# A change to a kernel

A Trainium2 kernel in raw Bass. Each change is traced through the code before it is run; then its result is given, and at the end why.

## The inputs

From the reference program:

~~~python
D_MODEL = 1024
BATCH = 1
SEQ = 256
DEPTH = 1
DN_HEADS = 4
DN_HEAD_DIM = 128
DN_WIDTH = DN_HEADS * DN_HEAD_DIM
DN_CONV = 4
DN_CHUNK = 64
MB_HEADS = 8
MB_HEAD_DIM = 64
MB_WIDTH = MB_HEADS * MB_HEAD_DIM
MB_BLOCK = 256
MB_TOPK = 3
MB_QCHUNK = 32
N_BRANCH = 2
IN_COLS = 4 * DN_WIDTH + 2 * DN_HEADS + 4 * MB_WIDTH + N_BRANCH * D_MODEL
NORM_EPS = 1e-6
LRU_W = 256
LRU_BLOCKS = 4
LRU_BLOCK_W = LRU_W // LRU_BLOCKS
LRU_C = 8.0
CONV_W = 4
MLSTM_HEADS = 4
MLSTM_HEAD_DIM = 64
MLSTM_W = MLSTM_HEADS * MLSTM_HEAD_DIM
MLSTM_CHUNK = 64
SB_HEADS = 4
SB_HEAD_DIM = 64
SB_W = SB_HEADS * SB_HEAD_DIM
SB_BLOCK = 128
FF = ((8 * D_MODEL // 3 + 255) // 256) * 256
EPS = 1e-6
SPLIT_SIZES = (LRU_W, LRU_W, 2 * MLSTM_W, MLSTM_W, MLSTM_W, MLSTM_HEADS, MLSTM_HEADS,
               SB_W, SB_W, SB_W, D_MODEL, D_MODEL, D_MODEL)
IN_COLS_2 = sum(SPLIT_SIZES)
GRID_W = 64
N_MEM = 256
HEAD_DIM = 64
NA_HEADS = 6
NA_WIDTH = NA_HEADS * HEAD_DIM
NA_WIN_ROWS = 8
NA_WIN_COLS = 16
def setup_inputs(seed=0):
    out = dict(first_inputs(seed))
    for name, value in second_inputs(seed + 1).items():
        if name != "x":
            out[name + "_2"] = value
    for name, value in third_inputs(seed + 2).items():
        if name != "x":
            out[name + "_3"] = value
    return out
def setup_inputs(seed=0):
    import zlib
    import numpy as np
    out = dict(_drawn_inputs(seed))
    spreads = {}
    factors = {'g_pre': 3.109,
     'g_post': 3.6,
     'dn_norm_g': 3.835,
     'norm_mix_g_2': 2.998,
     'lru_ba_2': 8.0,
     'lru_bx_2': 8.0,
     'mlstm_ig_b_2': 31.297,
     'norm_mix_g_3': 3.825,
     'norm_mem_g_3': 26.001,
     'na_rpb_3': 35.48,
     'rw_mu_w_3': 33.098,
     'rw_w2_3': 8.598,
     'rw_a0_3': 3.324,
     'rw_k_k_3': 43.4,
     'rw_k_a_3': 4.801,
     'rw_ln_g_3': 45.096,
     'rw_ln_b_3': 43.984,
     'norm_ffn_g_3': 23.167,
     'norm_final_g_3': 8.112,
     'norm_ffn_g_2': 5.696}
    for name, (base, spread) in spreads.items():
        noise = np.random.default_rng([zlib.crc32(name.encode()), seed]).standard_normal(out[name].shape)
        drawn = base * np.exp(spread * noise) if base else spread * noise
        out[name] = jnp.asarray(drawn.astype(out[name].dtype))
    for name, factor in factors.items():
        out[name] = (out[name] * factor).astype(out[name].dtype)
    return out
~~~

## The kernel

This version passes the check below. Parts that the changes do not touch are left out, as marked.

~~~python
from collections import Counter
from contextlib import ExitStack
import concourse.bass as bass
from concourse import mybir
import numpy as np
F32 = mybir.dt.float32
ALU = mybir.AluOpType
ACT = mybir.ActivationFunctionType
AX_X = mybir.AxisListType.X
P = 128
S = 256
TT = S // P
D = 1024
DC = D // P
BANK = 512
TILE = 512
# ... lines 17 to 34 left out
EXP, CAP, EFF = 16, 2 * S // 16, 2 * D
# ... lines 36 to 97 left out
class Chain:
    def __init__(self, engine, sem):
        self.engine, self.sem, self.n = engine, sem, 0
# ... lines 101 to 104 left out
class Chip:
    def __init__(self, nc, ctx, ins):
        self.nc, self.ins = nc, ins
        def sb(name, *shape):
            return ctx.enter_context(nc.sbuf_tensor(name, [P, *shape], F32))
# ... lines 110 to 118 left out
        self.hT = sb("hT", DC, S)
# ... lines 120 to 127 left out
        self.ps = ctx.enter_context(nc.psum_tensor("ps", [P, 8, BANK], F32))
        def sem(name):
            return ctx.enter_context(nc.semaphore(name))
# ... lines 131 to 136 left out
        self.psum_free = [sem(f"psum_free{u}") for u in range(2)]
        self.tiles = [0] * RING
        self.copied = [0] * 2
# ... lines 140 to 144 left out
        self.loads = sem("loads")
# ... lines 146 to 153 left out
        self.earlier = dict(self.stages)
        return self.block
    def wait_finished(self, engine, *names):
        for name in names:
            if self.earlier[name]:
                engine.wait_ge(self.finished[name], self.earlier[name])
# ... lines 160 to 183 left out
class Scratch:
    def __init__(self, k, first_slot=2):
        self.k, self.at, self.end = k, first_slot * SLOT, RING * SLOT
# ... lines 187 to 196 left out
    for slot, before, dst, src in loads:
        sp.wait_ge(k.tile_done[slot], before + 1)
        sp.dma_start(dst, src).then_inc(k.w_landed[slot], 16)
def each_tile(engine, n, first_slot, body, skip=0):
    if n // 2 > skip // 2:
        with engine.Fori(skip // 2, n // 2) as i:
            for u in range(2):
                body(i, u, (first_slot + u) % 2)
    if n % 2 and skip < n:
        body(n // 2, 0, first_slot)
class Stream:
    def __init__(self, k, parts, chunks=DC):
        self.k, self.parts, self.chunks = k, parts, chunks
        for part in parts:
            n = part["tiles"]
            first = k.next_slot
            part["first_slot"] = first
            part["start"], part["copied"] = list(k.tiles), list(k.copied)
            for slot, m in ((first, (n + 1) // 2), (1 - first, n // 2)):
                k.tiles[slot] += m
                k.copied[slot] += m
            k.next_slot = (first + n) % 2
        early = 2
        for part in parts:
            part["skip"] = min(early, part["tiles"])
            assert part["skip"] in (0, 2, part["tiles"])
            early -= part["skip"]
# ... lines 224 to 226 left out
    def ahead(self):
        loads = []
        for part in self.parts:
            for n in range(part["skip"]):
                slot = (part["first_slot"] + n) % 2
                loads.append((slot, part["start"][slot] + n // 2, *self.tile(part, n, slot)))
        return loads
def project(k, hT, stream, narrow=None, vector=None, between=None, sync=None, gpsimd=None, ahead=()):
# ... lines 235 to 247 left out
    def _(sp):
# ... lines 249 to 251 left out
        for n, part in enumerate(stream.parts):
# ... lines 253 to 257 left out
            each_tile(sp, part["tiles"], part["first_slot"], load, skip=part["skip"])
        issue(k, sp, ahead)
    @block.tensor
    def _(pe):
        k.wait_finished(pe, "vector", "scalar", "gpsimd")
        for index, part in enumerate(stream.parts):
            if narrow and index == 1:
                w, out, n, landed = narrow
                pe.wait_ge(k.late_landed, landed)
                for t in range(TT):
                    for c in range(chunks):
                        last = nc.tensor.matmul(k.ps[:, 4, t * n:(t + 1) * n], hT[:, c, t * P:(t + 1) * P], w[:, c, :],
# ... lines 270 to 273 left out
            src = part.get("src", hT)
            def multiply(i, u, slot):
                wt = k.ring[:, slot * SLOT:(slot + 1) * SLOT].rearrange("p (c n) -> p c n", n=TILE)
                pe.wait_ge(k.w_landed[slot], i * 16 + 16 * (part["start"][slot] + 1))
                pe.wait_ge(k.psum_free[slot], i + (part["copied"][slot] + 1))
# ... lines 279 to 290 left out
            each_tile(pe, part["tiles"], part["first_slot"], multiply)
# ... lines 292 to 294 left out
    def _(act):
        k.wait_finished(act, "tensor", "vector", "gpsimd")
        for index, part in enumerate(stream.parts):
# ... lines 298 to 302 left out
            def copy(i, u, slot):
# ... lines 304 to 307 left out
                last.then_inc(k.psum_free[slot], 1)
            each_tile(act, part["tiles"], part["first_slot"], copy)
# ... lines 310 to 324 left out
def wait_copied(k, dve, part):
    first, n = part["first_slot"], part["tiles"]
    for slot, m in ((first, (n + 1) // 2), (1 - first, n // 2)):
        if m:
            dve.wait_ge(k.psum_free[slot], part["copied"][slot] + 1 + m)
# ... lines 330 to 347 left out
def tok_part(k, w, col, width, tiles, rows, at, func=ACT.Copy):
    return {"w": columns(w, col, width), "width": width, "tiles": tiles, "channel_major": False,
            "out": to_tok(k, rows, at, width), "func": func}
def gate_part(k, w, col, tiles, gate, chunk=0):
    def out(n, b):
        return gate[:, bass.ds(n * (TILE // P) + (chunk + 2 * b), 2), :]
    return {"w": columns(w, col, TILE), "width": TILE, "tiles": tiles, "channel_major": True, "out": out, "func": ACT.Sigmoid}
class Merge:
    STEPS = {"branch_read": 12, "branch_done": 10, "merged": 4, "out_done": 3, "stats_ready": 2, "added": 4, "normed": 2, "turned": 4, "hT_act": 2, "hT_dve": 2}
    def __init__(self, k, name, branches, w_out, slots=(0, 1, 2, 3, 4), earlier=None, order=None):
        self.order = order or [(p, b) for p in range(DC // 2) for b in range(len(branches))]
        self.branches, self.loads, self.out = branches, [], []
        for n, br in enumerate(branches):
            slot = slots[n]
            at = slot * SLOT + br.get("at", 0)
            br["weights"] = k.ring[:, at:at + br["chunks"] * D].rearrange("p (c n) -> p c n", n=D)
            br["slot"], br["before"] = slot, None if "landed" in br else k.claim(slot)
            self.loads.append((slot, br["before"], br["weights"], br["w"].rearrange("(c p) n -> p c n", p=P)))
        for half in range(2):
            slot = slots[len(branches) + half]
            before = k.claim(slot)
            self.out.append((slot, before))
            self.loads.append((slot, before, k.slot(slot, D), w_out[half * TILE:(half + 1) * TILE, :].rearrange("(c p) n -> p c n", p=P)))
        self.rows = k.xs
        self.mixed = k.xn[:, :, :].rearrange("p t n -> p (t n)").rearrange("p (c s) -> p c s", s=S)
        self.before = self.STEPS if earlier else Counter()
        m = earlier
        self.branch_done, self.branch_read, self.merged, self.out_done = \
            (m.branch_done, m.branch_read, m.merged, m.out_done) if m else [k.sem(f"{name}_{what}") for what in ("branch_done", "branch_read", "merged", "out_done")]
        self.stats_ready, self.added, self.normed = (m.stats_ready, m.added, m.normed) if m else [k.sem(f"{name}_{what}") for what in ("stats_ready", "added", "normed")]
        self.turned, self.hT_act, self.hT_dve = (m.turned, m.hT_act, m.hT_dve) if m else [k.sem(f"{name}_{what}") for what in ("turned", "hT_act", "hT_dve")]
# ... lines 379 to 406 left out
def merge_branches(k, dve, m):
    nc = k.nc
    done = 0
    for i, (p, b) in enumerate(m.order):
        br = m.branches[b]
        pair = slice(2 * p, 2 * p + 2)
# ... lines 413 to 418 left out
        gate = br["gate"][:, pair, :]
        if b == 0:
            nc.vector.tensor_tensor(m.mixed[:, pair, :], sums, gate, ALU.mult).then_inc(m.branch_read, 1)
            continue
        nc.vector.tensor_tensor(gate, sums, gate, ALU.mult).then_inc(m.branch_read, 1)
        dve.wait_ge(m.branch_read, m.before["branch_read"] + i + 1)
        add = nc.vector.tensor_tensor(m.mixed[:, pair, :], m.mixed[:, pair, :], gate, ALU.add)
# ... lines 426 to 429 left out
def output_product(k, pe, m, t, h, c):
    if (t, h) == (0, 0) and c % 2 == 0:
        pe.wait_ge(m.merged, m.before["merged"] + c // 2 + 1)
    slot, before = m.out[c // 4]
    if (t, h) == (0, 0) and c % 4 == 0:
        pe.wait_ge(k.w_landed[slot], 16 * (before + 1))
    product = k.nc.tensor.matmul(k.ps[:, 4 + 2 * t + h, :], m.mixed[:, c, t * P:(t + 1) * P], k.slot(slot, D)[:, c % 4, h * BANK:(h + 1) * BANK],
                                 start=c == 0, stop=c == DC - 1)
    if (t, h) == (1, 1) and c % 4 == 3:
        product.then_inc(k.tile_done[slot], 1)
    elif c == DC - 1:
        product.then_inc(m.out_done, 1)
# ... lines 442 to 447 left out
def turned_scalar(k, act, m, t, gain):
    act.wait_ge(m.turned, m.before["turned"] + 2 * t + 1)
    for c in range(DC // 2):
        last = k.nc.scalar.activation(k.hT[:, c, t * P:(t + 1) * P], k.ps[:, 4 + 2 * t, c * P:(c + 1) * P], ACT.Copy, scale=gain(c))
    last.then_inc(m.hT_act, 1)
def turned_vector(k, dve, m, t, gain):
    dve.wait_ge(m.turned, m.before["turned"] + 2 * t + 2)
    for c in range(DC // 2, DC):
        last = k.nc.vector.tensor_scalar(k.hT[:, c, t * P:(t + 1) * P], k.ps[:, 5 + 2 * t, (c - DC // 2) * P:(c - DC // 2 + 1) * P], gain(c), None, ALU.mult)
    last.then_inc(m.hT_dve, 1)
class MergeStats:
    def __init__(self, k):
        self.sums, self.half, self.root, self.rstd = [k.stat[:, 8 * n:8 * n + 8] for n in range(4)]
# ... lines 461 to 464 left out
def first_merge(k, m, tiles, ahead):
    nc = k.nc
    st = MergeStats(k)
    gate, gain = k.tok[:, 1536:1536 + D], k.tok[:, 2560:2560 + D]
    junk = m.branches[1]["gate"][:, :, :].rearrange("p c s -> p (c s)").rearrange("p (t n) -> p t n", t=TT)
# ... lines 470 to 477 left out
    def _(sp):
        k.wait_finished(sp, "tensor", "vector", "scalar", "gpsimd")
        sp.dma_start(gate, k.ins["b_ada"][:, 2 * D:3 * D].partition_broadcast(P).rearrange("p a n -> p (a n)")).then_inc(gain_landed, 16)
# ... lines 481 to 486 left out
    def _(pe):
# ... lines 488 to 502 left out
        def project_rows(tile, bank, t, chunks):
            for c in chunks:
                last = nc.tensor.matmul(k.ps[:, bank, 0:tile["width"]], k.hT[:, c, t * P:(t + 1) * P], k.slot(tile["slot"], TILE)[:, c, 0:tile["width"]],
# ... lines 506 to 522 left out
    def _(dve):
# ... lines 524 to 526 left out
        k.vchain(nc.vector.tensor_tensor(gate, gate, k.ps[:, 4:6, :].rearrange("p b n -> p (b n)"), ALU.add))
        nc.vector.tensor_tensor(gain, gain, gate, ALU.mult).then_inc(row_read, 1)
# ... lines 529 to 543 left out
    def _(act):
# ... lines 545 to 568 left out
        for t in range(TT):
# ... lines 570 to 579 left out
            nc.scalar.activation(rows[:, t, S:2 * S], k.ps[:, 2 * t + 1, 0:S], ACT.Sigmoid)
# ... lines 581 to 599 left out
def convolve(k, dve, first, chunks, weights, dst):
    nc = k.nc
    for tap in range(4):
        for c in range(chunks):
            src = k.chan[:, first + c, PAD - 3 + tap:PAD - 3 + tap + S]
            if tap == 0:
                last = nc.vector.tensor_scalar(dst[:, c, 0:S], src, weights(tap, c), None, ALU.mult)
            else:
                last = nc.vector.scalar_tensor_tensor(out=dst[:, c, 0:S], in0=src, scalar=weights(tap, c),
                                                      in1=dst[:, c, 0:S], op0=ALU.mult, op1=ALU.add)
# ... lines 610 to 617 stand in the diff
            slot = k.next_slot
            k.next_slot = 1 - slot
            before = k.claim(slot)
# ... lines 621 to 626 stand in the diff
            w = k.slot(slot, TILE)
            for n in range(TILE // P):
                unit = 2 * i + n // 2
# ... lines 630 to 636 stand in the diff
                    elif c == DC - 1 and n == 3:
                        product.then_inc(k.tile_done[slot], 1)
                    yield
    def copy(self, k, act, unit):
        slot, before, gate = self.tiles[unit // 2]
        if unit % 2 == 0:
            act.wait_ge(self.done, unit // 2 + 1)
# ... lines 644 to 650 stand in the diff
    def diagonal(bank, at, lhs, rhs, g):
        for m in range(4):
            for q in (low, high):
                last = nc.tensor.matmul(k.ps[q, bank, at + m * 64:at + (m + 1) * 64], lhs[q, 4 * g + m, :], rhs[q, 4 * g + m, :], start=True, stop=True)
        return last
    for n in range(1, 6):
        before = 4 * (n - 1)
        for g in range(2):
            if n > 1:
                pe.wait_ge(k.inverse_updates, before - 2 + g + 1)
# ... lines 661 to 667 left out
    before = 4 * 5
# ... lines 669 to 684 left out
    def sums(bank, at=0):
        return k.ps[:, bank, at:at + 256].rearrange("p (m n) -> p m n", m=4)
    for n in range(1, 6):
        before = 4 * (n - 1)
# ... lines 689 to 695 left out
    before = 4 * 5
# ... lines 697 to 705 left out
def matrices(ap):
    def f(n, m=None):
        a = ap[:, n * P:(n + (m or 1)) * P]
        return a if m is None else a.rearrange("p (m n) -> p m n", m=m)
# ... lines 710 to 740 left out
def head(k, x, ahead):
# ... lines 742 to 808 left out
    def _(act):
        k.wait_finished(act, "tensor", "vector", "gpsimd")
        for u in range(2):
            act.sem_inc(k.psum_free[u], 1)
# ... lines 813 to 828 left out
        for c in (2, 3, 6, 7):
            act.wait_ge(k.products, X_TURNED + c // 2 + 1)
            act.wait_ge(k.vectors, MOD[c // 4])
            nc.scalar.activation(k.hT[:, c, :], chunk(c), ACT.Identity, bias=shift(c), scale=scale(c))
        k.finish(act, "scalar")
    @block.vector
    def _(dve):
# ... lines 836 to 841 left out
        for half in range(2):
# ... lines 843 to 854 left out
            for c in (4 * half, 4 * half + 1):
                dve.wait_ge(k.products, X_TURNED + c // 2 + 1)
                nc.vector.tensor_scalar(k.hT[:, c, :], chunk(c), scale(c), shift(c), ALU.mult, ALU.add)
        k.finish(dve, "vector")
    k.advance(pools=1, products=DC // 2 + 3, vectors=1 + TT + 4, activations=2 + MOD_TILES // 2)
class FirstScratch(Scratch):
    def __init__(self, k):
        super().__init__(k)
        n8 = 8 * P
        self.qkv = self.take(12 * S).rearrange("p (c s) -> p c s", s=S)
        self.norms = self.take(8 * S)
        self.tok = self.take(2 * TT * 512)
        self.k_tok, self.v_tok = [self.tok[:, n * n8:(n + 1) * n8].rearrange("p (m n) -> p m n", m=8) for n in range(2)]
        self.A_at = self.take(2 * n8)
        self.A, self.A_t = matrices(self.A_at[:, 0:n8]), matrices(self.A_at[:, n8:2 * n8])
        self.U, self.X, self.Y, self.qk, self.u_new = [matrices(self.take(n8)) for _ in range(5)]
        self.vb, self.kb = matrices(self.norms[:, 0:n8]), matrices(self.norms[:, n8:2 * n8])
        self.kd = matrices(self.take(4 * P))
        self.gain = self.take(P)
        self.beta, self.g, self.g_neg, self.G, self.eG, self.eGr, self.t1, self.t2 = [k.stat[:, 8 * n:8 * n + 8] for n in range(8)]
        self.ea, self.G_neg = k.stat[:, 64:68], k.stat[:, 72:80]
def delta_inputs(k, s, parts):
# ... lines 877 to 947 left out
    def softplus_and_beta(act):
# ... lines 949 to 952 left out
        nc.scalar.activation(th(s.beta), k.small[:, :, 0:4], ACT.Sigmoid).then_inc(k.activations, 1)
# ... lines 954 to 1027 left out
def delta_and_attention(k, s, fill, qT, kT, v, scale, mask, gate, out, yT, ahead):
# ... lines 1029 to 1062 left out
    turned, copied, mixed, finished = [k.sem(f"moba_{what}") for what in ("turned", "copied", "mixed", "finished")]
    y_turned, zeroed = k.sem("first_y_turned"), k.sem("delta_zeroed")
    block = k.next_stage()
    @block.sync
    def _(sp):
        k.wait_finished(sp, "tensor", "vector", "scalar", "gpsimd")
        issue(k, sp, fill.loads[2:])
        issue(k, sp, ahead)
    @block.gpsimd
    def _(pool):
        k.wait_finished(pool, "tensor", "vector", "scalar")
        nc.gpsimd.memset(Y(0, 8)[high, :, 0:64], 0.0).then_inc(zeroed, 1)
# ... lines 1075 to 1085 stand in the diff
        spend(10)
        pe.wait_ge(triangles, 1)
        invert_tensor(k, pe, spend, d_t, a21_t, d_x, d_y, d_u)
        spend(3)
        pe.wait_ge(whole_done, 2)
        pe.wait_ge(zeroed, 1)
        for n in range(8):
            nc.tensor.matmul(k.ps[:, 4 + n // 4, (n % 4) * P:(n % 4 + 1) * P], Y(n), vb(n), start=True, stop=True)
            if n == 3:
                for h in range(4):
                    last = nc.tensor.matmul(k.ps[:, 6, h * P:(h + 1) * P], kb(4 + h), Y(4 + h), start=True, stop=True)
# ... lines 1097 to 1142 left out
        def mix(u):
            pe.wait_ge(copied, u + 1)
# ... lines 1145 to 1186 left out
    def _(dve):
# ... lines 1188 to 1228 left out
        def finish(u):
# ... lines 1230 to 1232 left out
            nc.vector.tensor_tensor(by_parity(y_mb, u), by_parity(y_mb, u), by_parity(gate, u), ALU.mult).then_inc(finished, 1)
# ... lines 1234 to 1258 left out
    def _(act):
# ... lines 1260 to 1263 left out
        def copy(u):
# ... lines 1265 to 1267 left out
            nc.scalar.copy(probs_t[u], k.ps[:, b:b + n // BANK, :].rearrange("p b n -> p (b n)")).then_inc(copied, 1)
# ... lines 1269 to 1292 left out
def first_layer(k, x):
# ... lines 1294 to 1304 left out
    fill = GateFill(k, "first_gates", [(w[0, :, 4104 + n * TILE:4104 + (n + 1) * TILE], k.gates(2, n // 2)[:, n % 2 * 4:n % 2 * 4 + 4, :]) for n in range(4)])
    s = FirstScratch(k)
    beside, counts = delta_inputs(k, s, (*stream.parts[0:3], stream.parts[5]))
    project(k, k.hT, stream, narrow=(k.narrow_w[:, 0:64].rearrange("p (c n) -> p c n", n=8), k.small[:, :, 0:8], 8, 16 * LATE), ahead=fill.loads[0:2], **beside)
    k.advance(**counts)
    m = Merge(k, "first", [
        {"rows": lambda c: k.chan[:, c, PAD:PAD + S], "w": k.ins["w_proj_dn"][0], "chunks": 4, "gate": k.gates(2, 0)},
        {"rows": lambda c: k.chan[:, 4 + c, PAD:PAD + S], "w": k.ins["w_proj_mb"][0], "chunks": 4, "gate": k.gates(2, 1)},
# ... lines 1313 to 1318 left out
    tiles = second_layer_first_tiles(k)
# ... lines 1320 to 1327 left out
class SecondScratch(Scratch):
    def __init__(self, k):
        super().__init__(k, first_slot=3)
        self.qk = self.take(4 * S).rearrange("p (c s) -> p c s", s=S)
        self.xa = self.take(2 * S).rearrange("p (c s) -> p c s", s=S)
        self.gates_w = self.take(2 * 2 * P).rearrange("p (w c n) -> p w c n", w=2, c=2)
        self.lru = [self.take(2 * S).rearrange("p (c s) -> p c s", s=S) for _ in range(5)]
        self.diag = self.take(8 * P).rearrange("p (m n) -> p m n", n=P)
        self.w_s = [self.take(4 * (t + 1) * P).rearrange("p (h n) -> p h n", h=4) for t in range(TT)]
        self.w_t = [self.take(4 * (t + 1) * P).rearrange("p (j h q) -> p j h q", j=t + 1, h=4) for t in range(TT)]
        self.z, self.mag_z = [self.take(4 * (S + P)).rearrange("p (h n) -> p h n", h=4) for _ in range(2)]
        self.sp = k.xs[:, :, :].rearrange("p t n -> p (t n)")[:, 0:4 * (S + P)].rearrange("p (h n) -> p h n", h=4)
        self.f, self.mag, self.i, self.b, self.rows = [k.stat[:, 8 * n:8 * n + 8] for n in range(5)]
        self.rate, self.lru_mag = k.stat[:, 64:66], k.stat[:, 66:68]
def lru_and_weights(k, s, parts, out):
# ... lines 1343 to 1349 left out
    SOFTPLUS, GATES, DECAYS, ROOT, GELU = [a0 + n for n in (1, 2, 3, 4, 5)]
# ... lines 1351 to 1383 left out
    def gates(act):
        act.wait_ge(k.products, GATE_SUMS)
        for c in range(2):
            nc.scalar.activation(r[:, c, :], k.ps[:, 6, c * S:(c + 1) * S], ACT.Sigmoid, bias=k.col("lru_ba_2", c))
            last = nc.scalar.activation(i[:, c, :], k.ps[:, 7, c * S:(c + 1) * S], ACT.Sigmoid, bias=k.col("lru_bx_2", c))
# ... lines 1389 to 1446 left out
def memory_and_sticks(k, s, fill, out, yT, m):
# ... lines 1448 to 1460 left out
    def pair(g):
# ... lines 1462 to 1464 left out
    turned, copied, mixed, finished = [k.sem(f"mlstm_{what}") for what in ("turned", "copied", "mixed", "finished")]
    z_done, z_read, kept, summed, inside, summed_up = [k.sem(f"sticks_{what}") for what in ("z_done", "z_read", "kept", "summed", "inside", "summed_up")]
    passed, exps, sticks_done, y_copied, y_turned = [k.sem(f"sticks_{what}") for what in ("passed", "exps", "done", "y_copied", "y_turned")]
    block = k.next_stage()
    @block.sync
    def _(sp):
        k.wait_finished(sp, "tensor", "vector", "scalar", "gpsimd")
        issue(k, sp, m.loads[2:3])
        sp.dma_start(*m.loads[1][2:]).then_inc(m.branches[1]["landed"], 16)
        issue(k, sp, fill.loads[2:])
# ... lines 1475 to 1485 stand in the diff
                half = slice(64 * (h % 2), 64 * (h % 2) + 64)
                last = nc.tensor.matmul(k.ps[:, score_bank[t] + h % 2, h // 2 * S:h // 2 * S + keys], qk[half, h // 2, t * P:(t + 1) * P],
                                        qk[half, 2 + h // 2, 0:keys], start=True, stop=True)
            last.then_inc(scored, 1)
        def turn_weights(t):
            pe.wait_ge(weights, t + 1)
            for j in range(t + 1):
                for h in range(4):
                    last = nc.tensor.transpose(k.ps[:, turned_bank[t] + j, h * P:(h + 1) * P], w_s[t][:, h, j * P:(j + 1) * P], k.const("ident"))
            last.then_inc(turned, 1)
        def mix(t):
            pe.wait_ge(copied, t + 1)
# ... lines 1498 to 1539 left out
        pe.wait_ge(copied, 2)
# ... lines 1541 to 1561 left out
    def _(dve):
# ... lines 1563 to 1588 left out
        def read_sticks(g):
            dve.wait_ge(z_done, g + 1)
            k.vchain(nc.vector.tensor_scalar(z[:, pair(g)], k.ps[:, 4 + 2 * g:6 + 2 * g, 0:W], SB_D ** -0.5, None, ALU.mult))
            softplus_vector(k, dve, z[:, pair(g)], mag[:, pair(g)]).then_inc(z_read, 1)
        def keep(g):
            dve.wait_ge(kept, g + 1)
            k.vchain(nc.vector.scalar_tensor_tensor(out=sp_[:, pair(g)], in0=z[:, pair(g)], scalar=0.0, in1=mag[:, pair(g)], op0=ALU.max, op1=ALU.add))
            nc.vector.tensor_tensor(sp_[:, pair(g), 0:P], sp_[:, pair(g), 0:P], over(k.const("upper_strict"), 2), ALU.mult)
            nc.vector.tensor_tensor(sp_[:, pair(g), S:W], sp_[:, pair(g), S:W], over(k.const("upper_strict"), 2), ALU.mult).then_inc(inside, 1)
        def pass_on(g):
            dve.wait_ge(summed, g + 1)
            k.vchain(nc.vector.tensor_tensor(z[:, pair(g)], z[:, pair(g)], k.ps[:, 4 + 2 * g:6 + 2 * g, 0:W], ALU.subtract))
            nc.vector.tensor_tensor(z[:, pair(g), 0:P], z[:, pair(g), 0:P], over(k.const("neg_not_upper_strict"), 2), ALU.add)
            nc.vector.tensor_tensor(z[:, pair(g), S:W], z[:, pair(g), S:W], over(k.const("neg_not_upper_strict"), 2), ALU.add).then_inc(passed, 1)
# ... lines 1603 to 1619 left out
    def _(act):
# ... lines 1621 to 1625 left out
        def copy(t):
            act.wait_ge(turned, t + 1)
            nc.scalar.copy(w_t[t].rearrange("p j h q -> p (j h q)"), k.ps[:, turned_bank[t]:turned_bank[t] + t + 1, :].rearrange("p b n -> p (b n)")).then_inc(copied, 1)
        def softplus(g):
            act.wait_ge(z_read, g + 1)
            softplus_scalar(k, mag[:, pair(g)]).then_inc(kept, 1)
        def exponential(g):
            act.wait_ge(passed, g + 1)
            nc.scalar.activation(z[:, pair(g)], z[:, pair(g)], ACT.Exp).then_inc(exps, 1)
# ... lines 1635 to 1661 left out
def second_merge_and_ffn(k, m, dst, stream, early, ahead):
    nc = k.nc
    st = MergeStats(k)
    junk = m.branches[1]["gate"][:, :, :].rearrange("p c s -> p (c s)").rearrange("p (t n) -> p t n", t=TT)
    gain_of = lambda c: k.col("norm_ffn_g_2", c)
    part, = stream.parts
    n_tiles, first, start, free = part["tiles"], part["first_slot"], part["start"], part["copied"]
# ... lines 1669 to 1702 left out
    def turned_copied(engine, n):
        engine.wait_ge(k.psum_free[slot_of(n)], free[slot_of(n)] + n // 2 + 2)
    def raw(n, g, kh):
        return ffn_slot(k, slot_of(n))[:, g, kh * half_dc:(kh + 1) * half_dc, :]
    def tokens(t, kh):
        return k.hT[:, kh * half_dc:(kh + 1) * half_dc, t * P:(t + 1) * P]
# ... lines 1709 to 1802 left out
    def _(act):
# ... lines 1804 to 1807 left out
        def turned_copy(n):
            act.wait_ge(turned, n + 1)
            nc.scalar.copy(dst[:, 2 * S * n:2 * S * (n + 1)], k.ps[:, turn_bank(n), :]).then_inc(k.psum_free[slot_of(n)], 1)
# ... lines 1811 to 1895 left out
class FfnOut:
    def __init__(self, k):
        self.tiles, self.loads = [], []
        for slot, first, n in ((2, 0, 4), (3, 4, 4), (4, 8, 4), (5, 12, 4), (0, 16, 4), (1, 20, 2)):
            before = k.claim(slot)
            self.tiles.append((slot, before, first, n))
            w = k.ins["w_ffn_out_2"][0][first * P:(first + n) * P, :].rearrange("(c p) n -> p c n", p=P)
            self.loads.append((slot, before, k.slot(slot, D)[:, 0:n, :], w))
        self.early, self.late = self.loads[0:4], self.loads[4:6]
        self.out_done, self.added, self.scaled, self.stats_ready, self.twice_ready, self.weighed = [
            k.sem(f"ffn_{what}") for what in ("out_done", "added", "scaled", "stats_ready", "twice_ready", "weighed")]
        self.normed, self.turned, self.hT_act, self.hT_dve = [k.sem(f"ffn_{what}") for what in ("normed", "turned", "hT_act", "hT_dve")]
        self.gain_landed = k.sem("ffn_gain_landed")
        self.before = Counter()
        self.rows = k.xn
# ... lines 1911 to 1918 left out
def ffn_out(k, f, act_t, first, ahead):
# ... lines 1920 to 1936 left out
    def _(pe):
        k.wait_finished(pe, "vector", "scalar", "gpsimd")
        def product(t, h, c, order):
# ... lines 1940 to 1945 left out
        for c in order:
            for h in range(2):
                last = product(0, h, c, order)
# ... lines 1949 to 1951 left out
        for c in order[0:16]:
            for h in range(2):
                last = product(1, h, c, order)
# ... lines 1955 to 1957 left out
        for c in order[16:22]:
            last = product(1, 0, c, order)
        last.then_inc(f.out_done, 1)
        for c in order[16:22]:
            if c == order[18]:
                turn_normed(k, pe, f, 0)
            last = product(1, 1, c, order)
            if c in (11, 15):
                last.then_inc(k.tile_done[f.tile_of(c)[0]], 1)
        def project_rows(bank, t, chunks):
            for c in chunks:
                last = nc.tensor.matmul(k.ps[:, bank, 0:first["width"]], k.hT[:, c, t * P:(t + 1) * P], k.slot(first["slot"], TILE)[:, c, 0:first["width"]],
# ... lines 1970 to 2050 left out
def second_layer(k, stream):
    nc, w = k.nc, k.ins["w_in_2"]
    s = SecondScratch(k)
    fill = GateFill(k, "second_gates", [(w[0, :, 2312 + n * TILE:2312 + (n + 1) * TILE], k.gates(3, n // 2)[:, n % 2 * 4:n % 2 * 4 + 4, :]) for n in range(2, 6)])
    beside, counts = lru_and_weights(k, s, stream.parts[0:2], k.chan[:, 0:2, PAD:PAD + S])
    project(k, k.hT, stream, ahead=fill.loads[0:2], **beside)
    k.advance(**counts)
    names = ("w_out_lru_2", "w_out_mlstm_2", "w_out_sb_2")
    m = Merge(k, "second", [{"rows": lambda c, n=n: k.chan[:, (0, 4, 6)[n] + c, PAD:PAD + S], "w": k.ins[name][0], "chunks": 2,
                             "gate": k.gates(3, n), **({"at": 2 * D, "landed": k.sem("second_b_landed")} if n == 1 else {})} for n, name in enumerate(names)],
# ... lines 2061 to 2081 left out
class RwkvScratch:
    def __init__(self, k):
        n6 = 6 * S
        first = 2 * SLOT
        def chans(n):
            return k.ring[:, first + n * n6:first + (n + 1) * n6].rearrange("p (d s) -> p d s", s=S)
        self.r, self.kt, self.v, self.b, self.a, self.w_log, self.L, self.prod = [chans(n) for n in range(8)]
        at = first + 8 * n6
        self.tmp = k.ring[:, at:at + 10 * S].rearrange("p (c s) -> p c s", s=S)
        at += 10 * S
        self.lora = k.ring[:, at:at + 2 * RW_W].rearrange("p (d n) -> p d n", d=2)
        at += 2 * RW_W
        self.lat = k.ring[:, at:at + 2 * S].rearrange("p (d s) -> p d s", d=2)
        at += 2 * S
        self.lat_g = k.ring[:, at:at + S]
        assert at + S <= RING * SLOT
        self.g_w = k.lora_g[:, :]
        self.decay_c = k.stat[:, 0:24].rearrange("p (d j) -> p d j", j=4)
        self.rk = k.stat[:, 24:48]
        W = RW_M * 64
        def squares(ap):
            return ap.rearrange("p (m n) -> p m n", n=64)
        self.A_t, self.X, self.Y, self.U, self.ak = [squares(k.ring[:, n * W:(n + 1) * W]) for n in range(5)]
        at = first + 5 * n6
        self.rb = squares(k.ring[:, at:at + W])
        self.rkm = squares(k.chan[:, 6:16, :].rearrange("p c s -> p (c s)")[:, 0:W])
        at += W
        self.tokens = [k.ring[:, at + n * TT * 768:at + (n + 1) * TT * 768].rearrange("p (d n) -> p d n", n=P) for n in range(4)]
        assert 5 * W <= first and at + 4 * TT * 768 <= RING * SLOT
        self.XA = k.ring[:, first + n6:first + 2 * n6].rearrange("p (d n) -> p d n", n=P)
        self.XW, self.Z, self.W1 = [squares(k.ring[:, first + (2 + n) * n6:first + (3 + n) * n6]) for n in range(3)]
        self.y, self.bonus = self.U, self.ak
        self.bias = [k.ring[:, n:n + NA_H * S].rearrange("p (h n) -> p h n", h=NA_H) for n in (first + 4 * n6, first + 6 * n6)]
        self.bias_landed, self.bias_ready = k.sem("bias_landed"), k.sem("bias_ready")
        rest = Scratch(k, first_slot=0)
        rest.at = first + 7 * n6
        self.scores = [rest.take(3 * S) for _ in range(2)]
        self.probs_t = [rest.take(3 * S) for _ in range(2)]
        self.gain, self.offset = rest.take(RW_W), rest.take(RW_W)
        self.sq, self.extra = [rest.take(TT * RW_W).rearrange("p (t n) -> p t n", t=TT) for _ in range(2)]
def mem_rows(k):
    return k.xn[:, :, :].rearrange("p t n -> p (t n)").rearrange("p (c s) -> p c s", s=S)
def rwkv_inputs(k, s, shifted_parts):
# ... lines 2125 to 2221 left out
    def latent(act):
        act.wait_ge(k.vectors, MIXED)
        nc.scalar.activation(lat_g, k.chan[:, 16, PAD:PAD + S], ACT.Sigmoid)
# ... lines 2225 to 2239 left out
    def sigmoids(dst, bias, t):
        def read(act):
            act.wait_ge(k.products, (W_SUMS, A_SUMS)[t])
            for n in range(6):
                nc.scalar.activation(dst[:, n, :], k.ps[:, 4 + n // 2, n % 2 * S:(n % 2 + 1) * S], ACT.Sigmoid, bias=k.col(bias, n))
            nc.scalar.copy(k.tokens(768)[:, t, RW_W:2 * RW_W], k.ps[:, 7, 0:RW_W]).then_inc(k.activations, 1)
        return read
# ... lines 2247 to 2376 left out
        before = v0 + 2 * GROUPS * 4
# ... lines 2378 to 2394 left out
        before = p0 + 2 * GROUPS * 4
# ... lines 2396 to 2570 left out
def group_norm_and_attentions(k, s, fill, out, branch_loads):
# ... lines 2572 to 2578 left out
    scored, shifted, probs, turned, copied, mixed, finished = [k.sem(f"third_{what}") for what in (
# ... lines 2580 to 2585 left out
    def bank(u):
        return 6 - 2 * (u % 2)
# ... lines 2588 to 2600 left out
    block = k.next_stage()
    @block.sync
    def _(sp):
        k.wait_finished(sp, "tensor", "vector", "scalar", "gpsimd")
        sp.dma_start(gain, k.ins["rw_ln_g_3"].partition_broadcast(P).rearrange("p a n -> p (a n)")).then_inc(gains_landed, 16)
        sp.dma_start(offset, k.ins["rw_ln_b_3"].partition_broadcast(P).rearrange("p a n -> p (a n)")).then_inc(gains_landed, 16)
        sp.wait_ge(rows_summed, 2)
        issue(k, sp, fill.loads[1:2])
        issue(k, sp, (branch_loads[0], branch_loads[2]))
        issue(k, sp, fill.loads[2:4])
# ... lines 2611 to 2621 stand in the diff
                nc.tensor.matmul(k.ps[:, 4 + 2 * n + t, 0:RW_W], k.const("ident"), both[:, t, 0], start=True, stop=False)
                last = nc.tensor.matmul(k.ps[:, 4 + 2 * n + t, 0:RW_W], k.const("anti"), both[:, 1 - t, 1], start=False, stop=True)
            last.then_inc(rows_summed, 1)
        def score(u):
            if u < 2:
                pe.wait_ge(rows_read, u + 1)
            else:
                pe.wait_ge(finished, u - 1)
            t, r = tile(u), u % 2
            if u < LOCAL:
                pe.wait_ge(s.bias_ready, t + 1)
# ... lines 2633 to 2648 left out
        def mix(u):
            pe.wait_ge(copied, u + 1)
# ... lines 2651 to 2800 left out
    def _(act):
# ... lines 2802 to 2805 left out
        def copy(u):
            act.wait_ge(turned, u + 1)
            n = TT * half(u) * P
            nc.scalar.copy(s.probs_t[u % 2][:, 0:n], k.ps[:, bank(u):bank(u) + 2, :].rearrange("p b n -> p (b n)")[:, 0:n]).then_inc(copied, 1)
# ... lines 2810 to 2836 left out
class Annex:
    def __init__(self, k, tiles):
        chan = k.chan[:, :, :].rearrange("p c s -> p (c s)")[:, 0:SLOT]
        self.places = {6: k.constants[:, LASTING_CONSTANTS:LASTING_CONSTANTS + SLOT], 7: chan, 8: k.tok[:, 0:SLOT], 9: k.tok[:, SLOT:2 * SLOT]}
        beyond = k.chan[:, :, :].rearrange("p c s -> p (c s)")[:, SLOT:SLOT + D]
        self.split = {10: [k.x[:, 0, :], k.x[:, 1, :], beyond, k.tok[:, 2 * SLOT:2 * SLOT + D]]}
        self.held = [*self.places, *self.split]
        self.landed = k.sem("annex_landed")
        self.all_landed = 16 * (len(self.places) + 4 * len(self.split))
        self.done = k.sem("annex_done")
        self.tiles = tiles
# ... lines 2848 to 2856 left out
    tiles = []
# ... lines 2858 to 2860 left out
def third_merge_and_experts(k, m, ahead, tiles, annex, out):
# ... lines 2862 to 2870 left out
    QUARTER, LAST_BANKS = BANK // 2, (7, 3)
# ... lines 2872 to 2880 left out
    hT = k.hT[:, :, :].rearrange("p c s -> p (c s)")
    xn = k.xn[:, :, :].rearrange("p t n -> p (t n)")
    gated, hidden_rows = hT[:, 0:TILE], hT[:, TILE:2 * TILE]
    act_t = hT[:, 2 * TILE:3 * TILE].rearrange("p (i j n) -> p i j n", i=4, j=4)
# ... lines 2885 to 2894 left out
    GATES, NJ = DC // 2, EFF // TILE
# ... lines 2896 to 2922 left out
    def tile_is_done(engine, e, q, opening=False):
# ... lines 2924 to 2969 left out
    def _(pe):
        k.wait_finished(pe, "vector", "scalar", "gpsimd")
        def gather(hot, chunks, bank=GATHERED):
# ... lines 2973 to 2981 left out
        def logits(t, chunks, turned):
# ... lines 2983 to 2985 left out
            for c in chunks:
                last = nc.tensor.matmul(k.ps[:, LOGITS + t, 0:EXP], k.hT[:, c, t * P:(t + 1) * P], router[:, c, :], start=c == 0, stop=c == DC - 1)
            if chunks[-1] == DC - 1:
                last.then_inc(k.products, 1)
        def last_product(quarter, c):
            slot, _ = m.out[c // 4]
            at = BANK + quarter * QUARTER
            product = nc.tensor.matmul(k.ps[:, LAST_BANKS[quarter], 0:QUARTER], m.mixed[:, c, P:2 * P], k.slot(slot, D)[:, c % 4, at:at + QUARTER],
                                       start=c == 0, stop=c == DC - 1)
            if quarter and c % 4 == 3:
                product.then_inc(k.tile_done[slot], 1)
            elif c == DC - 1:
                product.then_inc(m.out_done, 1)
# ... lines 2999 to 3038 left out
        for bank, src, ready in ((CHOSEN_PLACES, chosen, CHOSEN), (PLACES, number, NUMBERED)):
# ... lines 3040 to 3069 left out
        def release(product, q, opening):
            if opening and q in annex.held:
                product.then_inc(annex.done, 1)
            else:
                product.then_inc(k.tile_done[ring_place(q, opening)[0]], 1)
# ... lines 3075 to 3080 left out
        def down_products(e, j, h, opening):
            for i in range(4):
                last = nc.tensor.matmul(k.ps[32 * i:32 * i + 32, Y + h, :], act_t[:, i, j, :],
                                        down_row(2 * GATES + j, i, opening)[:, h * BANK:(h + 1) * BANK], start=j == 0, stop=j == NJ - 1)
            if (j, h) == (NJ - 1, 0):
                last.then_inc(first_half, 1)
            return last
        def last_tile_and_ways(e):
            j = NJ - 1
# ... lines 3090 to 3100 left out
        def expert(e, opening=False, closing=False):
            for n in range(GATES):
# ... lines 3103 to 3106 left out
                for g, bank in enumerate((GATE, UP)):
# ... lines 3108 to 3111 left out
                    for cc in range(2):
                        if opening and q == 0:
                            pe.wait_ge(xe_ready, cc + 1)
                        for j in range(NJ):
# ... lines 3116 to 3119 left out
                    if closing and n >= GATES // 2:
# ... lines 3121 to 3125 left out
                if not opening and not closing:
# ... lines 3127 to 3134 left out
            for i in range(4):
                last = nc.tensor.transpose(k.ps[:, TURNED, i * P:(i + 1) * P], hidden_rows[:, i::4], k.const("ident"))
            last.then_inc(turned, 1)
            turn_way(e)
            pe.wait_ge(act_ready, e + 1)
            pe.wait_ge(y_copied[1], e + 1)
            for j in range(NJ - 1 if closing else NJ):
                q = 2 * GATES + j
                landed(e, q, opening)
                for h in range(2):
                    if j == 0 and h == 1 and not closing and not opening:
# ... lines 3146 to 3152 stand in the diff
                        pe.wait_ge(hot_ready, 1)
                    last = gather(hot_next, (2 * j, 2 * j + 1), UP)
                    if j == NJ - 1:
                        last.then_inc(gathered, 1)
            if closing:
                last_tile_and_ways(e)
                return
            pe.wait_ge(way_ready, e + 1)
            for h in range(2):
                pe.wait_ge(y_copied[h], e + 2)
# ... lines 3163 to 3167 left out
        expert(EXP - 1, closing=True)
        k.finish(pe, "tensor")
    @block.scalar
    def _(act):
        k.wait_finished(act, "tensor", "vector", "gpsimd")
        def gate(e, opening=False):
# ... lines 3174 to 3190 left out
        gate(0, True)
        down(0)
        result(0, True)
        with act.Fori(1, EXP) as e:
            gate(e)
# ... lines 3196 to 3214 left out
    def _(dve):
# ... lines 3216 to 3231 left out
        def copy_rows(t, h):
            dve.wait_ge(m.turned, m.before["turned"] + 2 * t + h + 1)
            nc.vector.tensor_copy(k.hT[:, 4 * h:4 * h + 4, t * P:(t + 1) * P], k.ps[:, 4 + 2 * t + h, :].rearrange("p (c s) -> p c s", s=P)).then_inc(m.hT_dve, 1)
# ... lines 3235 to 3242 left out
        def copy_quarter(quarter):
            dve.wait_ge(m.turned, m.before["turned"] + 4 + quarter)
            c = 4 + 2 * quarter
            nc.vector.tensor_copy(k.hT[:, c:c + 2, P:2 * P], k.ps[:, LAST_BANKS[quarter], 0:QUARTER].rearrange("p (c s) -> p c s", s=P)).then_inc(m.hT_dve, 1)
# ... lines 3247 to 3340 left out
    before = k.claim(slot)
# ... lines 3342 to 3354 left out
        q_part, k_part, keys, values,
        *[gate_part(k, w, 2816 + n * TILE, 1, k.gates(3, n // 2), n % 2 * 4) for n in range(2)],
    ])
def memory_keys(k):
    return k.xs[:, 0, 0:2 * S].rearrange("p (c s) -> p c s", s=S)
def memory_values(k):
    return k.xs[:, 0, 2 * S:4 * S].rearrange("p (t n) -> p t n", t=TT)
def third_layer(k, stream, out):
    w = k.ins["w_in_3"]
    s = RwkvScratch(k)
    beside, counts = rwkv_inputs(k, s, stream.parts[0:2])
# ... lines 3366 to 3372 stand in the diff
        {"rows": lambda c: k.chan[:, 6 + c, PAD:PAD + S], "w": k.ins["w_branch_rw_3"][0], "chunks": 3, "gate": k.gates(3, 1)},
        {"rows": lambda c: k.chan[:, 3 + c, PAD:PAD + S], "w": k.ins["w_branch_mem_3"][0], "chunks": 2, "gate": k.gates(3, 2)},
    ], k.ins["w_out_3"][0], slots=(2, 0, 3, 1, 4), earlier=k.merge)
    group_norm_and_attentions(k, s, fill, k.xn, m.loads)
    tiles = expert_tiles(k)
    annex = Annex(k, tiles)
    ahead = [(u, k.tiles[u], k.slot(u, TILE).rearrange("p c n -> p (c n)"), tiles[u](0)) for u in (5, 2, 0, 3, 1, 4)]
    third_merge_and_experts(k, m, ahead, tiles, annex, out)
def program(nc, x, ins, out):
    with ExitStack() as ctx:
        k = Chip(nc, ctx, ins)
# ... lines 3384 to 3400 left out
~~~

## The check

Each version is built for the chip and then run in the instruction-level simulator with its race detector on. The run must end, and the outputs must be finite and agree with the reference within bounds. A version can fail by a data race, a semaphore race, a deadlock, NaN or inf, wrong values, a read of memory that it has not written, or a refusal by the build. The simulator fills memory that was never written with NaN and refuses most reads of bytes that still belong to an earlier tile.

## Change 1, to the kernel above

~~~diff
--- before.py
+++ after.py
@@ -610,8 +610,8 @@
         k.vchain(last)
 class GateFill:
     UNITS = 2
-    def __init__(self, k, name, tiles, first_slot=None):
-        self.tiles, self.loads = [], []
+    def __init__(self, k, name, tiles, first_slot=None, first_bank=0):
+        self.tiles, self.loads, self.first_bank = [], [], first_bank
         if first_slot is not None:
             k.next_slot = first_slot
         for w, gate in tiles:
@@ -621,6 +621,8 @@
             self.tiles.append((slot, before, gate))
             self.loads.append((slot, before, k.slot(slot, TILE), w.rearrange("(c p) n -> p c n", p=P)))
         self.done, self.read = k.sem(f"{name}_done"), k.sem(f"{name}_read")
+    def bank(self, unit):
+        return (unit + self.first_bank) % 4
     def products(self, k, pe):
         for i, (slot, before, gate) in enumerate(self.tiles):
             pe.wait_ge(k.w_landed[slot], 16 * (before + 1))
@@ -630,7 +632,7 @@
                 if n % 2 == 0 and unit >= 4:
                     pe.wait_ge(self.read, unit - 3)
                 for c in range(DC):
-                    product = k.nc.tensor.matmul(k.ps[:, unit % 4, n % 2 * S:(n % 2 + 1) * S], w[:, c, n * P:(n + 1) * P], k.hT[:, c, :],
+                    product = k.nc.tensor.matmul(k.ps[:, self.bank(unit), n % 2 * S:(n % 2 + 1) * S], w[:, c, n * P:(n + 1) * P], k.hT[:, c, :],
                                                  start=c == 0, stop=c == DC - 1)
                     if c == DC - 1 and n == 1:
                         product.then_inc(self.done, 1)
@@ -644,7 +646,7 @@
         else:
             act.wait_ge(k.tile_done[slot], before + 2)
         pair = slice(unit % 2 * 2, unit % 2 * 2 + 2)
-        k.nc.scalar.activation(gate[:, pair, :], k.ps[:, unit % 4, :].rearrange("p (c s) -> p c s", s=S), ACT.Sigmoid).then_inc(self.read, 1)
+        k.nc.scalar.activation(gate[:, pair, :], k.ps[:, self.bank(unit), :].rearrange("p (c s) -> p c s", s=S), ACT.Sigmoid).then_inc(self.read, 1)
 def invert_tensor(k, pe, spend, A_t, A21_t, X, Y, U):
     nc = k.nc
     low, high = slice(0, 64), slice(64, 128)
@@ -1075,11 +1077,12 @@
         k.finish(pool, "gpsimd")
     @block.tensor
     def _(pe):
-        k.wait_finished(pe, "vector", "scalar", "gpsimd")
         more = fill.products(k, pe)
         def spend(n):
             for _ in range(n):
                 next(more, None)
+        spend(3)
+        k.wait_finished(pe, "vector", "scalar", "gpsimd")
         for n in range(8):
             last = nc.tensor.transpose(k.ps[:, 4 + n // 4, (n % 4) * P:(n % 4 + 1) * P], A(n), k.const("ident"))
         last.then_inc(a_turned, 1)
@@ -1475,11 +1478,12 @@
         issue(k, sp, m.loads[0:1])
     @block.tensor
     def _(pe):
-        k.wait_finished(pe, "vector", "scalar", "gpsimd")
         more = fill.products(k, pe)
         def spend(n):
             for _ in range(n):
                 next(more, None)
+        spend(3)
+        k.wait_finished(pe, "vector", "scalar", "gpsimd")
         def score(t):
             keys = (t + 1) * P
             for h in range(4):
@@ -2611,11 +2615,12 @@
         issue(k, sp, branch_loads[1:2])
     @block.tensor
     def _(pe):
-        k.wait_finished(pe, "vector", "scalar", "gpsimd")
         more = fill.products(k, pe)
         def spend(n):
             for _ in range(n):
                 next(more, None)
+        spend(4)
+        k.wait_finished(pe, "vector", "scalar", "gpsimd")
         def sum_rows(n, src):
             both = src.rearrange("p (h t d c) n -> p t d c h n", h=2, t=TT, d=2)
             for t in range(TT):
@@ -3146,7 +3151,7 @@
                         pe.wait_ge(xe_ready, e + GATES + 2)
                     last = down_products(e, j, h, opening)
                 release(last, q, opening)
-                if closing:
+                if closing and j < NJ - 2:
                     idle_products(UP)
                 if opening:
                     if j == 0:
@@ -3366,7 +3371,7 @@
     project(k, k.hT, stream, **beside)
     k.advance(**counts)
     fill = GateFill(k, "third_gates", [(w[0, :, 2816 + n * TILE:2816 + (n + 1) * TILE], k.gates(3, n // 2)[:, n % 2 * 4:n % 2 * 4 + 4, :]) for n in range(2, 6)],
-                    first_slot=0)
+                    first_slot=0, first_bank=3)
     rwkv(k, s, fill, k.xn)
     m = Merge(k, "third", [
         {"rows": lambda c: k.chan[:, c, PAD:PAD + S], "w": k.ins["w_branch_na_3"][0], "chunks": 3, "gate": k.gates(3, 0)},
~~~

### Trace

1. The hunks in order.
 - `GateFill.__init__`: adds `first_bank=0` and stores it.
 - `bank(unit)`: new, `(unit + self.first_bank) % 4`, so PSUM banks 0 to 3.
 - `products`: the matmul output bank becomes `self.bank(unit)`.
 - `copy`: the sigmoid's input bank becomes `self.bank(unit)`.
 - `delta_and_attention`, tensor block: `spend(3)` now precedes `k.wait_finished(pe, "vector", "scalar", "gpsimd")`.
 - `memory_and_sticks`: the same, `spend(3)`.
 - `group_norm_and_attentions`: the same, `spend(4)`.
 - `expert`: `idle_products(UP)` runs when `closing and j < NJ - 2`.
 - `third_layer`: the fill gets `first_bank=3`.

2. Bank map. With `first_bank=0`, units 0 to 7 use banks 0,1,2,3,0,1,2,3, as before. With 3 they use 3,0,1,2,3,0,1,2. Four tiles of two units give eight units. Unit 4 returns to the bank of unit 0 and waits `pe.wait_ge(self.read, unit - 3)`, that is read >= 1, which the sigmoid of unit 0 raises. Unit 7 waits for read >= 4, raised by unit 3, its bank's previous user. The rotation keeps the distance of four, and producer and consumer call the same method with the same `unit`. This closes. Both operands stay legal: TensorE writes PSUM, ScalarE reads it, and each matmul covers 256 fp32 columns of one bank.

3. What does one `next(more)` emit? `yield` stands inside `for c in range(DC)`, so one matmul each. `spend(3)` emits the wait `k.w_landed[slot] >= 16 * (before + 1)` and then c = 0, 1, 2 of unit 0, n = 0, into columns 0:256 of bank 0. `spend(4)` emits c = 0 to 3 into bank 3. Neither reaches c = 7, so no `done` or `tile_done` increment moves ahead. The total of matmuls is unchanged, since later `spend` calls draw from the same generator and a spent generator returns None.

4. Is a group split by other work harmed? The first matmul has start, then other PE work follows in banks 4 to 7 (`4 + n // 4` for the transposes of A, `4 + 2 * n + t` for the row sums). The Trainium skill's PSUM page states that clearing of written-bits covers one bank and the quadrants written, so writes to banks 4 to 7 leave bank 0's or 3's partial sum alone. Interleaving with `spend` was already how the fill ran. Closed.

5. Operands of the early matmuls. The stationary operand is `w`, slot data from `fill.loads[0:2]`, passed as `ahead` to `project` in layers one and two, so `issue(k, sp, ahead)` in the earlier stage starts it. The remaining loads, `fill.loads[2:]`, are not needed by three matmuls of tile 0. In layer three `group_norm_and_attentions` issues `loads[1:2]` and `loads[2:4]`; load 0 is therefore issued earlier, in lines left out. The semaphore wait precedes the matmul in all three, so no unlanded weight is read. No cycle appears either: nothing the early wait needs comes from the stage's own PE block.

6. The moving operand is `k.hT`. In `project` it is the source of every part without its own `src`, and the PE has already used it in that stage. Its earlier writers, `head`, the merges and `ffn_out`, belong to stages before that one and the projection waits for "vector", "scalar" and "gpsimd" at its start. For layer three, `rwkv` comes between; its printed scratch lies in `k.ring`, `k.chan`, `k.stat` and `k.lora_g`, not `hT`. No writer of `hT` is printed there. Closed on the printed code.

7. PSUM reuse in layers one and two: who last read bank 0? In `project`, tiles alternate slots and the PE guards each with `pe.wait_ge(k.psum_free[slot], i + (part["copied"][slot] + 1))`, raised by `last.then_inc(k.psum_free[slot], 1)` on ACT. The head adds one to each at the start, so a slot's tile j waits for j earlier copies. `GateFill.products` holds no `psum_free` wait. Therefore the final copy out of the slot that owns bank 0 is not ordered by that semaphore before the fill's first matmul; the removed order was `wait_finished`, on ACT's "scalar".

8. Does the weight wait supply that order? The load waits `tile_done[slot]`, a PE increment, so it shows the PE's product done, not ACT's copy. It does not close the question. The Trainium skill's PSUM page says a TensorE write beside a ScalarE read of one bank and quadrant is a collision, so an order must come from elsewhere.

9. Other sources. The PE also runs recurrence work in these stages: `delta_inputs` and `lru_and_weights` hand hooks to `project` through `**beside`, with counts of products, vectors and activations. Such products wait for vector and activation results; ACT is a strict FIFO, so one wait on an ACT result placed after the copies would cover them. The bank choice in the multiply (lines 279 to 290), the PE's tail (292 to 294) and the hooks are left out. `delta_inputs` also receives `stream.parts[5]`, so some vector work waits a late part through `wait_copied`. Whether the PE then waits for that vector work is not printed. The suspicion stays open and cannot be carried to a certain failure.

10. Layer three: the preceding stage is `rwkv`, whose final banks are left out. The early four matmuls go to bank 3 alone, and the constructor's new argument serves exactly that. Unit 1 (bank 0) starts after sixteen matmuls, beyond `spend(4)`, and so after `wait_finished`. The only early bank is 3. Its last reader in `rwkv` is unseen. Within the new stage, printed accesses use banks 4 to 7: `bank(u)` gives 6 or 4, two banks each. No printed conflict with the rotated order arises.

11. Neighbours of the moved wait. In `delta_and_attention` the transposes of A still follow `wait_finished`; in `memory_and_sticks` `score` does; in the third, `sum_rows` does. No other instruction lost its wait. The generator is created before use and `spend` is defined before the call.

12. `idle_products`: with EFF = 2048 and TILE = 512, NJ = 4. In closing the loop runs j = 0, 1, 2; the idle products now run for j = 0, 1 and not for j = 2. `release(last, q, opening)` stands before the guard and is untouched. The helper's body is left out, and no printed wait counts it. `last_tile_and_ways(e)` follows on the PE with one block less ahead, in program order.

13. Weighing. Bank rotation, weights, `hT`, group state and the idle removal close on the printed code. The riskiest new access is the early bank 0 write before ACT's stage end in layers one and two. A bank conflict is the first possible fault there, but the PE's hook waits in the earlier stage may order it. Only three matmuls move in each of these two stages, all into one bank, and bank 3 is chosen separately for the stage that differs. The forecast leans narrowly to a pass, with a data race as the alternative.

Verdict before the run: it passes the check (chance of passing: 56 in 100).

### Result

The version failed with a data race.

~~~text
PsumBankConflict: PSUM bank conflict (core 0): PE WRITE(ps) and the earlier Activation READ(ps) both use PSUM bank 0, partitions 0-31, and nothing orders them: the earlier instruction is Activation instruction #65 and engine PE is only synchronized with Activation instructions through #46.
Prior Instruction I-649 : ACT Activation wait:S[tile_done0]>=6 out=[dt.float32@tok_set+512:[[9216, 128], [1, 512]]] in=[dt.float32@ps_set:[[4096, 128], [1, 512]], 0, 1, 0] func=ActivationFunctionType.Copy 
Current Instruction I-796 :  PE Matmult wait:S[w_landed0]>=96 out=[dt.float32@ps_set:[[4096, 128], [1, 256]]] in=[dt.float32@hT_set:[[2048, 128], [1, 256]], dt.float32@ring_set:[[24576, 128], [1, 128]]] start_tensor_calc=True stop_tensor_calc=False tile_size=(128, 128) tile_position=(0, 0) 
~~~

## Trying a fix

Steps 7 and 8 found this: Activation #65, waiting tile_done0 >= 6, reads bank 0, I-796, waiting only w_landed0 >= 96, writes it, and nothing orders them; PE knows Activation through #46. The repair must order ACT's stage end before `spend(3)`, likewise in `memory_and_sticks`.

~~~diff
--- before.py
+++ after.py
@@ -1082,6 +1082,7 @@
             for _ in range(n):
                 next(more, None)
+        k.wait_finished(pe, "scalar")
         spend(3)
-        k.wait_finished(pe, "vector", "scalar", "gpsimd")
+        k.wait_finished(pe, "vector", "gpsimd")
         for n in range(8):
             last = nc.tensor.transpose(k.ps[:, 4 + n // 4, (n % 4) * P:(n % 4 + 1) * P], A(n), k.const("ident"))
@@ -1483,6 +1484,7 @@
             for _ in range(n):
                 next(more, None)
+        k.wait_finished(pe, "scalar")
         spend(3)
-        k.wait_finished(pe, "vector", "scalar", "gpsimd")
+        k.wait_finished(pe, "vector", "gpsimd")
         def score(t):
             keys = (t + 1) * P
~~~

ACT's "scalar" finish follows every projection copy, so bank 0 is free before the three early matmuls, which still run ahead of the vector and gpsimd waits. The same finish was awaited before the change, so no count moves and no deadlock arises. The remaining risks are a DVE reader of bank 0 in left-out lines and, in layer three, the unseen last reader of bank 3 before `spend(4)`. Chance of passing: 77 in 100.

The patched version passed the check.

The run confirms that waiting for ACT's stage end cures the collision; the patched version was not run on a chip. The patch may order more than needed: it waits for all ACT work of that stage, and whether any of it follows the last copy out of bank 0 stands in left-out lines. A wait on `psum_free` for the slot's last copy would be narrower. That "scalar" follows every projection copy rested on left-out lines. The hunks were not tested separately, and the message reports one conflict, so it does not show whether both stages had the fault.

## Why change 1 failed

The deciding rule is the Trainium skill's PSUM page: a TensorE write and a ScalarE read on one bank and quadrant at the same time collide without arbitration. Before the change, `k.wait_finished(pe, "vector", "scalar", "gpsimd")` stood ahead of the first fill matmul and held it behind ACT's stage. A chip could get an error and wrong data in the copy if they overlap, and wrong data also if the matmul writes first; the load's latency may often hide it (not run).

The trace in hindsight. Steps 7 and 8 reached the fault; steps 9 and 13 let it go. Step 9 said "The PE also runs recurrence work in these stages" and supposed that a hook's wait on ACT might follow the last copies. Nothing printed shows such a wait, and the message shows that PE had no order with ACT that late: a hook's dependence has to fall after the slot's last copy to help.

The printed code already gave both sides: the copy's only printed release is `last.then_inc(k.psum_free[slot], 1)`, and `products` waits only for `w_landed` before unit 4. The message adds to step 8 that the load starts at the same tile-done event as the copy, whose own wait is in lines left out.

Step 13 took "bank 3 is chosen separately" as support. An explicit bank in the third layer says nothing about bank 0 in the others. The patched version leaves that layer's `spend(4)` as the change wrote it and passes.

To carry over. When PE work moves ahead of a stage-end wait, find, for each PSUM bank it writes, the wait that orders its first write after the previous stage's last access to that bank by another engine. Weights that land after `tile_done` show only that the products ended, not that ACT has copied them out.
